# A change to a kernel

A Trainium2 kernel in raw Bass. Each change is traced through the code before it is run; then its result is given, and at the end why.

## The inputs

From the reference program:

~~~python
D_MODEL = 2048
BATCH = 1
SEQ = 512
DEPTH = 2
DEC_BATCH = 8
DEC_SEQ = 4
PAST_LEN = 4096
PAGE_SIZE = 128
PLE_DIM = 256
CONV_W = 4
EPS = 1e-6
N_EVEN = (DEPTH + 1) // 2
N_ODD = DEPTH // 2
DN_HEADS = 8
DN_DK = 128
DN_DV = 128
DN_W = DN_HEADS * DN_DV
DN_QKV = 2 * DN_HEADS * DN_DK + DN_W
DN_CHUNK = 64
GLA_HEADS = 4
GLA_DK = 128
GLA_DV = 256
GLA_KW = GLA_HEADS * GLA_DK
GLA_W = GLA_HEADS * GLA_DV
GLA_RANK = 16
GLA_GATE_NORM = 16.0
GLA_CHUNK = 16
AB_SIZES = (DN_QKV, DN_HEADS, DN_HEADS, DN_W, GLA_KW, GLA_KW, GLA_W, GLA_RANK, GLA_W)
AB_IN = sum(AB_SIZES)
AB_OUT = DN_W + GLA_W
SSD_HEADS = 16
SSD_HEADDIM = 64
SSD_W = SSD_HEADS * SSD_HEADDIM
SSD_GROUPS = 4
SSD_STATE = 64
SSD_XBC = SSD_W + 2 * SSD_GROUPS * SSD_STATE
SSD_CHUNK = 64
LRU_W = 1024
LRU_BLOCKS = 16
LRU_BS = LRU_W // LRU_BLOCKS
LRU_C = 8.0
CD_SIZES = (SSD_W, SSD_XBC, SSD_HEADS, LRU_W, LRU_W)
CD_IN = sum(CD_SIZES)
CD_OUT = SSD_W + LRU_W
kernel_name = 'hybrid_deltanet_gla_ssd_rglru_step'
~~~

The reference program's inputs, by name, type and shape:

~~~text
x_prompt: float32 [1, 512, 2048]
x_sample: float32 [8, 4, 2048]
state_dn: float32 [1, 8, 8, 128, 128]
state_dn_conv: float32 [1, 8, 3, 3072]
state_gla: float32 [1, 8, 4, 128, 256]
state_ssd: float32 [1, 8, 16, 64, 64]
state_ssd_conv: float32 [1, 8, 3, 1536]
state_lru: float32 [1, 8, 1024]
state_lru_conv: float32 [1, 8, 3, 1024]
p_prompt: float32 [2, 1, 512, 256]
p_sample: float32 [2, 8, 4, 256]
norm_g: float32 [2, 2048]
final_norm: float32 [2048]
ab_w_in: float32 [1, 2048, 7200]
dn_conv_w: float32 [1, 4, 3072]
dn_a_log: float32 [1, 8]
dn_dt_bias: float32 [1, 8]
dn_norm: float32 [1, 128]
gla_wa2: float32 [1, 16, 512]
gla_ba: float32 [1, 512]
gla_norm: float32 [1, 256]
ab_w_out: float32 [1, 2048, 2048]
cd_w_in: float32 [1, 2048, 4624]
ssd_conv_w: float32 [1, 4, 1536]
ssd_conv_b: float32 [1, 1536]
ssd_a_log: float32 [1, 16]
ssd_dt_bias: float32 [1, 16]
ssd_d: float32 [1, 16]
ssd_norm: float32 [1, 1024]
lru_conv_w: float32 [1, 4, 1024]
lru_conv_b: float32 [1, 1024]
lru_wa: float32 [1, 16, 64, 64]
lru_ba: float32 [1, 1024]
lru_wx: float32 [1, 16, 64, 64]
lru_bx: float32 [1, 1024]
lru_lambda: float32 [1, 1024]
cd_w_out: float32 [1, 2048, 2048]
ple_w_proj: float32 [2, 256, 2048]
ple_norm: float32 [2, 2048]
ple_w_gate: float32 [2, 2048, 2048]
~~~

## The kernel

This version passes the check below. Parts that the changes do not touch are left out, as marked.

~~~python
from contextlib import ExitStack
import concourse.bass as bass
from concourse import mybir
F32, F32R, BF16, U16 = mybir.dt.float32, mybir.dt.float32r, mybir.dt.bfloat16, mybir.dt.uint16
ALU = mybir.AluOpType
ACT = mybir.ActivationFunctionType
P = 128
D_MODEL, SEQ, NB, LS = 2048, 512, 8, 4
NS = NB * LS
T = SEQ + NS
NT = SEQ // P
KT = D_MODEL // P
# ... lines 13 to 15 left out
GLA_H, GLA_KW, GLA_W, GLA_R = 4, 512, 1024, 16
SSD_H, SSD_W, SSD_G, SSD_N = 16, 1024, 4, 64
SSD_XBC = SSD_W + 2 * SSD_G * SSD_N
LRU_W = 1024
TAPS = 4
HALF = T // 2
D0 = SEQ - HALF
# ... lines 23 to 72 left out
LEAD = {"dn": lambda h: 36 - 2 * max(0, h - 1), "gla": lambda h: (34, 28, 24, 20)[h], "bc": lambda _: 4,
        "ssd": lambda p: 30 - 2 * p, "lru": lambda j: (16, 14, 13, 12, 11, 10, 10, 10)[j]}
EARLY, LAST_GROUP = (14, 14), 22
PER_UNIT = {"dn_ln": 3, "dn_kb": 2, "dn_x": 6, "dn_tt": 6, "dn_u": 5, "dn_s": 4, "gl_at": 8, "gl_v": 2, "gl_o1": 2,
            "gl_snew": 2, "gl_um": 1, "gl_ed": 7, "gl_E": 7, "gl_qkt": 7, "gl_osq": 2, "sp_D": 2, "bc_b": 2,
            "bc_cb": 4, "tail_copied": 1, "nrm_ln": 1}
UNITS = [("ab_rows", 0)] + [("dn", h) for h in range(DN_H)] + [("gla", h) for h in range(GLA_H)] + [("ab_tail", 0)]
UNITS_CD = [("cd_rows", 0), ("bc", 0)] + [("ssd", p) for p in range(SSD_H // 2)] + \
           [("lru", j) for j in range(LRU_W // P)] + [("cd_tail", 0)]
def group_table():
    order, count = [], {}
    def add(unit, name, reader, value):
        order.append((unit, name, reader, value))
    def once(unit, name, reader):
        count[reader] = count.get(reader, 0) + 1
        add(unit, name, reader, count[reader])
    for t in range(NT + 1):
        if t == NT:
            once(("setup", 0), "pv", "in_copied")
        for i in range(2):
            once(("setup", 0), f"x{t}{i}", "in_copied")
    once(("norm", 0), "n", "nrm_ln")
    once(("setup", 0), "h0", "in_copied")
    once(("setup", 0), "h1", "in_copied")
    for unit in UNITS:
        kind, h = unit
        if kind == "ab_rows":
            once(unit, "c0", "rows_copied")
        if kind == "dn":
            for n, r, i in dn_groups():
                add(unit, n, r, PER_UNIT.get(r, 1) * h + i)
        if kind == "gla":
            for n, r, i in gla_groups(h):
                add(unit, n, r, PER_UNIT.get(r, 1) * h + i)
        if kind == "ab_tail":
            for i in range(3):
                once(unit, f"t{i}", "tail_copied")
    for layer in range(2):
        if layer:
            for unit in UNITS_CD:
                kind, h = unit
                if kind == "cd_rows":
                    once(unit, "eg", "rows_copied")
                    once(unit, "c0", "rows_copied")
                if kind == "bc":
                    add(unit, "bt", "bc_b", 1)
                    add(unit, "bts", "bc_b", 2)
                    for g in range(4):
                        add(unit, f"cb{g}", "bc_cb", g + 1)
                if kind == "ssd":
                    for n, r, i in ssd_groups(h):
                        add(unit, n, r, h // 2 + 1 if r == "sp_ln" else PER_UNIT.get(r, 1) * h + i)
                if kind == "lru":
                    add(unit, "r", "lr_r", h + 1)
                    add(unit, "i", "lr_i", h + 1)
                if kind == "cd_tail":
                    for i in range(3):
                        once(unit, f"t{i}", "tail_copied")
        once(("norm", 1 + 2 * layer), "n", "nrm_ln")
        for i in range(2):
            add(("gate", layer), f"p{i}", "p_lo", (KT + 2) * layer + i + 1)
        for c in range(KT):
            if layer and c:
                once(("gate", layer), f"y{c - 1}", "out_copied")
            once(("gate", layer), f"g{c}", "gate_read")
        once(("norm", 2 + 2 * layer), "n", "nrm_ln")
        if layer:
# ... lines 140 to 146 stand in the diff
dn_nwk y_smp dn_u dn_um dn_s dn_gs dn_snew dn_osq dn_o1 dn_rstd dn_y
gl_q gl_abs gl_m gl_l gl_G gl_eg gl_kd gl_kf gl_qg gl_ed gl_E gl_qkt gl_at gl_kend gl_v gl_s gl_um gl_gs gl_snew gl_osq
gl_o1 gl_ln gl_rstd gl_y
bc_conv bc_silu bc_b bc_cb
sp_conv sp_silu sp_D sp_ebc sp_A sp_v sp_um sp_s sp_gs sp_snew sp_i sp_o sp_y sp_sq pair_sum sp_ln sp_rstd sp_out
lr_conv lr_r lr_i lr_a lr_t lr_sq lr_hs lr_y
tail_copied tail_made sp_sel ssd_stored y_stored0 y_stored1 p_loaded p_hi p_lo wp_loaded0 wp_loaded1 gate_sig gate_read gate_done out_copied tok_rstd out_dve out_act out_smp""".split()
PARAM_ROWS = {
    "norm_g": (0, 0, 32), "final_norm": (0, 32, 16), "ple_norm": (0, 48, 32), "ssd_norm": (0, 80, 8),
    "dn_conv_w": (1, 0, 96), "gla_ba": (1, 96, 4), "dn_norm": (1, 100, 1), "gla_norm": (1, 101, 2),
    "ssd_conv_w": (2, 0, 48), "ssd_conv_b": (2, 48, 12), "lru_conv_w": (2, 60, 32), "lru_conv_b": (2, 92, 8),
    "lru_ba": (2, 100, 8), "lru_bx": (2, 108, 8), "lru_lambda": (2, 116, 8)}
PARAM_DMAS = len(PARAM_ROWS) + 7
ROW_DMAS = 7
def as_rows(ap):
    if len(ap.shape) == 1:
        return ap.rearrange("(c x) -> c x", x=P)
    if len(ap.shape) == 2:
        return ap.rearrange("l (c x) -> (l c) x", x=P)
    return ap.rearrange("l t (c x) -> (l t c) x", x=P)
def trunk(nc, I, O):
    with ExitStack() as ctx:
        def sb(name, shape, dt=F32):
            return ctx.enter_context(nc.sbuf_tensor(name, shape, dt))
        S = {n: ctx.enter_context(nc.semaphore("s_" + n)) for n in SEMS}
        psd = [ctx.enter_context(nc.psum_tensor(f"psd{i}", [P, 1024], F32)) for i in range(2)]
        psw = [ctx.enter_context(nc.psum_tensor(f"psw{i}", [P, 1024], F32)) for i in range(2)]
        xh, xl = sb("xh", [P, KT, T], F32R), sb("xl", [P, KT, T], F32R)
        arena = sb("arena", [P, KT * T])
        KH = KT // 2
        QH, NW = KT // 4, 6
        NQ = KT // QH
        w_raw = sb("w_raw", [P, NW, QH, P])
        w_hi, w_lo = sb("w_hi", [P, NW, QH, P], F32R), sb("w_lo", [P, NW, QH, P], F32R)
        with nc.sbuf_tensor("raws", [P, 6 * T], F32) as raws:
            pass
        rawsR = sb("rawsR", [P, 6 * T], F32R)
        with nc.sbuf_tensor("mix", [P, 5 * T], F32) as mix:
            pass
        mixR = sb("mixR", [P, 5 * T], F32R)
        stage = mix[:, 3 * T:5 * T].rearrange("p (e t) -> p e t", e=2)
        extra = sb("extra", [P, 4 * T])
        sbuf = sb("states", [P, 2048])
        hist = sb("hist", [P, 44, 36])
        smp = sb("smp", [P, 4, NB, TAPS - 1 + LS])
        pv = sb("pv", [P, 3 * P])
        cols = sb("cols", [P, NT + 1, P])
        rowG, rowB, rowlr = (mix[:, T * i:T * i + T] for i in range(3))
        ident, ones = sb("ident", [P, P]), sb("ones", [P, P])
        cb16 = sb("cb16", [P, 14 * P + P + P + 32 + T + 8 * 32 + 8], BF16)
        c32 = sb("c32", [P, 6 * 32 + 2 + 4], BF16)
        masks = sb("masks", [P, CUT + NS], BF16)
        sel = sb("sel", [P, 2, 4, 32])
        cst = sb("cst", [P, 8])
        egt = sb("egt", [P, SSD_H * 12 + 8])
        small = sb("small", [P, 64])
        selp = sb("selp", [P, P], F32R)
        rowR, onehot = sb("rowR", [P, T], F32R), sb("onehot", [P, 2, SSD_H], F32R)
        rstd = sb("rstd", [P, T])
        wa2 = sb("wa2", [P, GLA_KW])
        C32 = c32[:, 0:6 * 32].rearrange("p (l j) -> p l j", l=6)
        mine2, mine4 = c32[:, 6 * 32:6 * 32 + 2], c32[0:64, 6 * 32 + 2:6 * 32 + 6]
# ... lines 209 to 218 left out
        hD = nc.dram_tensor("hT_scratch", [KT, P, T], F32, kind="Internal").ap()
        def pvc(name, i, n=1):
            col, row, _ = PARAM_ROWS[name]
# ... lines 222 to 247 left out
        def hT(c):
            return arena[:, T * c:T * (c + 1)]
# ... lines 250 to 258 left out
        GROUPS = group_table()
        NO = {(u, n): i for i, (u, n, _, _) in enumerate(GROUPS)}
# ... lines 261 to 280 left out
        staged = {}
        for units in (UNITS, UNITS_CD):
            tiles = [d for u in units for part in "xvz" for d in RAW.get((u, part), []) if d not in DIRECT]
            for i, d in enumerate(tiles):
                staged[d] = i
        count = [0, 0]
        for d in sorted(staged):
            e = sum(count) % 2
            count[e] += 1
            staged[d] = (staged[d], e, 16 * count[e])
# ... lines 291 to 294 left out
        for d, t in enumerate(TILES):
# ... lines 296 to 299 left out
            elif d - 1 not in (first["out0"], first["out1"]):
# ... lines 301 to 317 left out
        LAST = (("gla", GLA_H - 1), ("lru", LRU_W // P - 1))
        target, early = {}, {}
        for ph, units, into in (("ab", UNITS, "out0"), ("cd", UNITS_CD, "out1")):
            last = SL * (ROWS[ph] + 1)
            for i, u in enumerate(units):
# ... lines 323 to 326 left out
                mine = [n for (v, n, _, _) in GROUPS if v == u]
# ... lines 328 to 337 left out
        mine = [n for (v, n, _, _) in GROUPS if v == LAST[0]]
        for j, n in enumerate(mine):
            here, ahead = (target[LAST[0], m] - first_slice("out0") for m in (n, mine[min(j + 1, len(mine) - 1)]))
            early[LAST[0], n] = (0, max(0, min(KT - 2, ahead + 3, here + SL - 1)))
# ... lines 342 to 357 left out
        for u in UNITS + UNITS_CD:
# ... lines 359 to 362 left out
            if u in (LAST[0], ("lru", LRU_W // P - 2), LAST[1]):
# ... lines 364 to 382 left out
        for u in UNITS + UNITS_CD:
            if u[0] in ("dn", "bc", "ssd", "lru"):
                smp_of[u] = max(smp_of.values(), default=0) + (2 if u[0] == "bc" else 1)
# ... lines 386 to 391 left out
        def y_sample(c):
            flat, i = (hist, c) if c < OUT_AT else (stage, c - OUT_AT)
# ... lines 394 to 406 left out
        def _(sp):
            def load_x(t):
                _, n = tok(t)
# ... lines 410 to 414 left out
            for q in range(NQ * len(TILES)):
                name, layer, starts, *_ = TILES[q // NQ]
# ... lines 417 to 429 left out
            for i, (flat, c0, c1) in enumerate(((hist, 0, P * OUT_AT), (stage, P * OUT_AT, D_MODEL))):
# ... lines 431 to 434 left out
        landed, count = [], [0] * NW
        for q in range(NQ * len(TILES)):
            count[q % NW] += 16 * len(TILES[q // NQ][2])
            landed.append(count[q % NW])
        @block.tensor
        def _(pe):
            at = [0]
            def dense_slice(n):
# ... lines 443 to 449 left out
                if head:
                    pe.wait_ge(S["x_hi"], KT * ph + k + 1)
                if k % QH == 0:
                    pe.wait_ge(S["lo_ready"], q + 1)
                out = psd[d % 2]
                for i, (w, x) in enumerate(((w_hi, xh), (w_lo, xh), (w_hi, xl))):
                    if head and i == 2:
                        pe.wait_ge(S["x_ready"], KT * ph + k + 1)
                    for half in range(2):
                        mm = pe.matmul(out[:, D0 + HALF * half:D0 + HALF * (half + 1)], w[:, r, k % QH, :],
# ... lines 460 to 466 left out
            def group(u, name):
# ... lines 468 to 470 left out
                if g >= 2:
                    _, _, reader, value = GROUPS[g - 2]
# ... lines 473 to 535 left out
            def norm(i):
                W = group(("norm", i), "n")
                pe.wait_ge(S["sq_added"], i + 1)
# ... lines 539 to 761 left out
            def ssd(p):
# ... lines 763 to 808 left out
                if p % 2:
                    W = group(u, "n")
                    pe.wait_ge(S["pair_sum"], GLA_H + p // 2 + 1)
                    all_tokens(W, ones[:, :], stage[:, 0, :], start=True, stop=True).then_inc(S["work_ready"], 1)
# ... lines 813 to 829 left out
            def y_transposes(c):
                W = group(("gate", 1), f"y{c}")
                pe.wait_ge(S["y_done"], c + 1)
                to_token_major(W, extra[:, T * (c % 2):T * (c % 2) + T]).then_inc(S["work_ready"], 1)
            def token_norm():
                W = group(("norm", 4), "n")
                pe.wait_ge(S["sq_summed"], 4 * (KT - 2))
                last = T * (2 + (KT - 1) % 2)
                for i, sums in enumerate((sbuf[:, T:2 * T], extra[:, last:last + T])):
                    if i:
                        pe.wait_ge(S["nrm_sq"], 4 * KT)
# ... lines 841 to 845 left out
            def gate(layer):
# ... lines 847 to 856 left out
                for c in range(KT):
# ... lines 858 to 862 left out
                    if c == 0:
                        _, _, reader, value = GROUPS[NO[u, "p1"]]
# ... lines 865 to 873 left out
            pe.wait_ge(S["dve_chain"], 1)
            for t in range(NT + 1):
                _, n = tok(t)
# ... lines 877 to 907 left out
            for u in UNITS:
                if u[0] == "ab_rows":
                    columns_of_rows(u)
                elif u[0] == "dn":
                    dn(u[1])
                elif u[0] == "gla":
# ... lines 914 to 922 left out
            for u in UNITS_CD:
# ... lines 924 to 929 left out
                elif u[0] == "bc":
                    bc()
                elif u[0] == "ssd":
                    ssd(u[1])
                elif u[0] == "lru":
# ... lines 935 to 944 left out
        def _(act):
            at, chained, stores, split, loaded = [0], [0], [0], [0, 0], [0, 0]
            def link(ins):
                chained[0] += 1
                ins.then_inc(S["act_chain"], 1)
                act.wait_ge(S["act_chain"], chained[0])
# ... lines 951 to 955 left out
            def store_tile(d):
                stores[0] = d + 1
                if d in staged:
                    i, e, n = staged[d]
                    act.wait_ge(S[f"dense_read{d % 2}"], d // 2 + 1)
                    act.dma_start(uT[i], stage[:, e, :]).then_inc(S[f"stage_stored{e}"], 16)
# ... lines 962 to 987 left out
            def square(i, c, before=None):
# ... lines 989 to 991 left out
                elif i:
# ... lines 993 to 995 left out
                if c >= 3:
                    act.wait_ge(S["sq_summed"], (KT - 2) * (i - 1) + c - 2)
                dst = sbuf[:, T:2 * T] if c == 0 else extra[:, T * (2 + c % 2):T * (3 + c % 2)]
                act.activation(dst, hT(c), ACT.Square).then_inc(S["nrm_sq"], 1)
            def norm(i):
                W = group(("norm", i), "n")
                rstd_of(W, rstd[:, :], 1.0 / D_MODEL, i + 1, S["nrm_rstd"], S["nrm_ln"])
            def hi_part(ph, c, y=None):
# ... lines 1004 to 1006 left out
                if src is None:
                    act.copy(xh[:, c, :], y).then_inc(S["x_hi"], 1)
                else:
                    act.mul(xh[:, c, :], hT(c), src[:, c:c + 1]).then_inc(S["x_hi"], 1)
# ... lines 1011 to 1019 left out
            def rows_ab():
# ... lines 1021 to 1023 left out
                act.wait_ge(S["h_stored"], 48)
# ... lines 1025 to 1052 left out
            def dn(h):
# ... lines 1054 to 1075 left out
                for n, _, _ in dn_groups()[5:21]:
# ... lines 1077 to 1093 left out
                act.wait_ge(S["z_loaded"], zloads[u])
                act.activation(z, z, ACT.Silu).then_inc(S["dn_z"], 1)
# ... lines 1096 to 1115 left out
            def gla(h):
# ... lines 1117 to 1142 left out
                if u == LAST[0]:
                    skip(u, "o0")
                act.wait_ge(S["z_loaded"], zloads[u])
                act.activation(raws[:, 4 * T:6 * T], raws[:, 4 * T:6 * T], ACT.Silu).then_inc(S["gl_z"], 1)
# ... lines 1147 to 1174 left out
            def ssd(p):
# ... lines 1176 to 1189 left out
                act.activation(raw_tile(u, "z"), raw_tile(u, "z"), ACT.Silu).then_inc(S["cd_z"], 1)
# ... lines 1191 to 1201 left out
                act.activation(stage[:, e, :], extra[:, 1024 + T * e:1024 + T * (e + 1)], ACT.Square).then_inc(S["sp_sq"], 1)
# ... lines 1203 to 1205 left out
            def lru(j):
# ... lines 1207 to 1218 left out
                if u != LAST[1]:
# ... lines 1220 to 1224 left out
                def gate_of(n):
                    fill(SL * (RAW[("lru", n), "z"][0] + 1) + 2)
                    act.wait_ge(*evicted(("lru", n), "z"))
                    act.activation(raw_tile(("lru", n), "z"), raw_tile(("lru", n), "z"), ACT.Silu).then_inc(S["cd_z"], 1)
                if u == LAST[1]:
# ... lines 1230 to 1235 left out
                elif not x_before_z(j):
# ... lines 1237 to 1246 left out
            def y_load(layer, k):
                nb = Y_BUFS[layer]
                if k == 0:
                    act.wait_ge(S["out_stored"], stored[LAST[0]] if layer == 0 else stored["lru", 6])
                if k == 3 and layer == 0:
                    act.wait_ge(S["gl_qkt"], 7 * GLA_H)
                if k >= nb:
                    act.wait_ge(S["x_ready"], KT * (1 + 3 * layer) + k - nb + 1)
# ... lines 1255 to 1258 left out
            def y_parts(layer, to):
                while split[layer] < to:
# ... lines 1261 to 1266 left out
                    elif layer == 0:
# ... lines 1268 to 1321 left out
            def y_copy(c):
                W = group(("gate", 1), f"y{c}")
                act.wait_ge(S["nrm_sq"], 3 * KT + c + 1)
                act.copy(hT(c)[:, 0:SEQ], W[:, 0:SEQ])
                act.copy(y_sample(c), W[0:NS, SEQ:SEQ + P]).then_inc(S["out_copied"], 1)
            def token_scales():
# ... lines 1328 to 1330 left out
                act.activation(token_rstd(NT, NS), W[0:NS, NT:NT + 1], ACT.Ln, bias=cst[0:NS, 0:1], scale=1.0 / D_MODEL)\
                   .then_inc(S["nrm_ln"], 1)
                act.wait_ge(S["nrm_ln"], 5)
# ... lines 1334 to 1342 left out
            act.wait_ge(S["dve_chain"], 1)
            act.wait_ge(S["pool_chain"], 1)
            u = ("setup", 0)
            for t in range(NT + 1):
                c0, n = tok(t)
                if t == NT:
# ... lines 1349 to 1351 left out
                    act.copy(pv[:, 2 * P:2 * P + 124], W[:, 2 * P:2 * P + 124]).then_inc(S["in_copied"], 1)
                for i in range(2):
                    W = group(u, f"x{t}{i}")
                    dst = arena[:, :].rearrange("p (c t) -> p c t", c=KT)[:, 8 * i:8 * i + 8, c0:c0 + n]
                    act.copy(dst, W[:, :].rearrange("p (c t) -> p c t", c=8)[:, :, 0:n]).then_inc(S["in_copied"], 1)
            split_hi(0)
            act.wait_ge(S["in_copied"], X_COPIED)
# ... lines 1359 to 1372 left out
            act.copy(hist[:, 0:24, 0:24], W[:, 0:768].rearrange("p (i r) -> p i r", i=24)[:, :, 0:24]).then_inc(S["in_copied"], 1)
            W = group(u, "h1")
            act.copy(hist[:, 24:36, 0:24], W[:, 0:288].rearrange("p (i r) -> p i r", i=12))
            act.copy(hist[:, 36:44, 0:32], W[:, 512:768].rearrange("p (i r) -> p i r", i=8)).then_inc(S["in_copied"], 1)
            for u in UNITS:
# ... lines 1378 to 1380 left out
                elif u[0] == "dn":
                    dn(u[1])
                elif u[0] == "gla":
# ... lines 1384 to 1395 left out
            for u in UNITS_CD:
                if u[0] == "cd_rows":
                    d = ROWS["cd"]
                    fill(SL * (d + 1) + 2)
                    act.wait_ge(S["h_stored"], 128)
# ... lines 1401 to 1409 left out
                elif u[0] == "bc":
                    bc()
                elif u[0] == "ssd":
                    ssd(u[1])
                elif u[0] == "lru":
# ... lines 1415 to 1425 left out
        def _(dve):
            at, chained, evac, split, used = [0], [0], [0], [0, 0], set()
            def go(ins):
                chained[0] += 1
                ins.then_inc(S["dve_chain"], 1)
            def wait_chain():
                dve.wait_ge(S["dve_chain"], chained[0])
# ... lines 1433 to 1439 left out
            def evacuate(d):
# ... lines 1441 to 1445 left out
                if d in DIRECT:
                    dst = raws[:, T * DIRECT[d]:T * DIRECT[d] + T]
                    u, part = TILES[d][4], TILES[d][5]
                    if u in CD:
                        m = CD.index(u)
                        assert m < 2 or (CD[m - 2], part) in used
                        if part == "x":
                            dve.wait_ge(S["x_read"], max(1, m))
                if d in staged:
                    _, e, n = staged[d]
                    dst = stage[:, e, :]
                    if n > 16:
                        dve.wait_ge(S[f"stage_stored{e}"], n - 16)
                if d in (first["ab"], first["cd"]):
                    dve.wait_ge(S["nrm_rstd"], 1 if d == first["ab"] else 3)
                dve.tensor_tensor(dst, psd[d % 2][:, D0:D0 + T], rstd[:, :], ALU.mult)\
# ... lines 1462 to 1484 left out
            def lo_part(ph, c, y=None):
                dve.wait_ge(S["x_hi"], KT * ph + c + 1)
                src = norm_scale(ph)
                if src is None:
                    dve.tensor_tensor(xl[:, c, :], y, xh[:, c, :].bitcast(F32), ALU.subtract).then_inc(S["x_ready"], 1)
                else:
                    dve.scalar_tensor_tensor(xl[:, c, :], hT(c), src[:, c:c + 1], xh[:, c, :].bitcast(F32), ALU.mult,
                                             ALU.subtract).then_inc(S["x_ready"], 1)
# ... lines 1493 to 1500 left out
            def token_scales():
                W = group(("gate", 1), f"y{KT - 1}")
                dve.wait_ge(S["nrm_sq"], 4 * KT)
                dve.tensor_copy(hT(KT - 1)[:, 0:SEQ], W[:, 0:SEQ])
# ... lines 1505 to 1512 left out
                for flat, n in ((hist, P * OUT_AT), (stage, P * (KT - OUT_AT))):
                    ys = flat[0:NS].rearrange("p a b -> p (a b)")[:, 0:n]
                    dve.tensor_scalar(ys, ys, token_rstd(NT, NS), None, ALU.mult).then_inc(S["out_smp"], 1)
            def conv_tap(tiles, tap, samples, wcol, bcol, dst, done, src=0):
                if tap:
                    wait_chain()
                for i in tiles:
# ... lines 1520 to 1528 left out
                    elif samples and tap == TAPS - 1 and i == tiles[-1]:
# ... lines 1530 to 1600 left out
            def rows_ab():
                base = SL * (ROWS["ab"] + 1) + 2
                fill(base)
                dve.wait_ge(S["h_stored"], 48)
# ... lines 1605 to 1623 left out
            def rows_cd():
                base = SL * (ROWS["cd"] + 1) + 2
                fill(base)
                dve.wait_ge(S["h_stored"], 128)
# ... lines 1628 to 1646 left out
            def dn(h):
# ... lines 1648 to 1693 left out
                if h == 0:
                    dve.wait_ge(S["h_stored"], 64)
# ... lines 1696 to 1761 left out
                dve.wait_ge(S["dn_z"], h + 1)
# ... lines 1763 to 1768 left out
            def gla(h):
# ... lines 1770 to 1845 left out
                for e in range(2):
                    W = group(u, f"o{e}")
                    dve.wait_ge(S["gl_osq"], 2 * h + e + 1)
                    dve.wait_ge(S["gl_z"], h + 1)
# ... lines 1850 to 1886 left out
            def ssd(p):
# ... lines 1888 to 1952 left out
                dve.wait_ge(S["cd_z"], p + 1)
                dve.tensor_tensor(y, t1, raw_tile(u, "z"), ALU.mult).then_inc(S["sp_y"], 1)
                used.add((u, "z"))
                if e2:
                    dve.wait_ge(S["sp_sq"], p + 1)
                    dve.tensor_tensor(stage[:, 0, :], stage[:, 0, :], stage[:, 1, :], ALU.add).then_inc(S["pair_sum"], 1)
# ... lines 1959 to 1969 left out
            def lru(j):
                u = ("lru", j)
                def conv_x(n):
                    used.add((("lru", n), "x"))
                    fill(SL * (RAW[("lru", n), "x"][0] + 1) + 2)
                    dve.wait_ge(*evicted(("lru", n)))
                    conv((0,), lambda i, w: pvc("lru_conv_w", 8 * w + n), lambda i: pvc("lru_conv_b", n),
                         lambda i: lru_slot(n, 0), smp_of["lru", n], S["lr_conv"], src=2 * (n % 2))
                if j == 0:
                    fill(target[u, "start"])
                    conv_x(0)
                x_first = x_before_z(j)
                skip(u, "r")
                skip(u, "i")
                if x_first:
                    conv_x(j + 1)
                if j:
                    free(("lru", j - 1))
                xc, y, ig, a, th, b, hs = (lru_slot(j, i) for i in range(7))
                dve.wait_ge(S["lr_a"], j + 1)
                go(dve.tensor_tensor(ig, ig, xc, ALU.mult))
                link(dve.tensor_tensor(b, a, a, ALU.mult))
                link(dve.scalar_tensor_tensor(b, b, 1.0, th, ALU.add, ALU.mult))
                dve.tensor_scalar(b, b, 1e-30, None, ALU.max).then_inc(S["lr_t"], 1)
                starts = a[:, SEQ:T].rearrange("p (b i) -> p b i", b=NB)[:, :, 0]
                bs = b[:, SEQ:T].rearrange("p (b i) -> p b i", b=NB)[:, :, 0]
                link(dve.tensor_tensor(small[:, 32:40], starts, hist[:, 36 + j, 24:32], ALU.mult))
                go(dve.memset(a[:, 0:1], 0.0))
                go(dve.memset(starts, 0.0))
                if u != LAST[1]:
                    fill(lru_middle(j))
                    if not x_first:
                        conv_x(j + 1)
                else:
                    y_parts(1, 4)
                dve.wait_ge(S["lr_sq"], j + 1)
                link(dve.tensor_tensor(b, b, ig, ALU.mult))
                link(dve.tensor_tensor(bs, bs, small[:, 32:40], ALU.add))
                dve.tensor_tensor_scan(hs, a, b, 0.0, ALU.mult, ALU.add).then_inc(S["lr_hs"], 1)
                def gated(n):
                    dve.wait_ge(S["lr_hs"], n + 1)
                    fill(SL * (RAW[("lru", n), "z"][0] + 1) + 2)
                    dve.wait_ge(S["cd_z"], SSD_H // 2 + n + 1)
                    dve.tensor_tensor(lru_slot(n, 1), lru_slot(n, 6), raw_tile(("lru", n), "z"), ALU.mult).then_inc(S["lr_y"], 1)
                    used.add((("lru", n), "z"))
                if u == LAST[1]:
                    gated(j - 1)
                    y_parts(1, 6)
                    fill(first_slice("out1") + 2)
                    y_parts(1, 11)
                    gated(j)
                    y_parts(1, KT - 2)
                elif not x_first:
                    gated(j)
            def y_parts(layer, to):
                while split[layer] < to:
                    k = split[layer]
                    lo_part(1 + 3 * layer, k, y_source(layer, k))
                    split[layer] += 1
            def out_proj(layer):
                for c in range(KT):
                    d = first[f"out{layer}"] + c
                    if c < KT - 1:
                        fill(SL * (d + 1))
# ... lines 2034 to 2042 stand in the diff
            def proj_lo(layer, c):
                dve.wait_ge(S["p_hi"], (KT + 2) * layer + c + 3)
                dve.tensor_tensor(wp_lo[:, c % 2], wp[:, c % 2], wp_hi[:, c % 2].bitcast(F32), ALU.subtract)\
                   .then_inc(S["p_lo"], 1)
            def gate(layer):
                u = ("gate", layer)
                for c in range(KT):
                    d = first[f"gate{layer}"] + c
                    if c < KT - 1 or layer:
                        fill(SL * (d + 1))
                    else:
                        last_tile(3)
                    dve.wait_ge(S["slice_done"], SL * (d + 1))
                    if c == 0:
                        dve.wait_ge(S["nrm_rstd"], 2 * layer + 2)
                    else:
                        dve.wait_ge(S["gate_done"], KT * layer + c)
                    e = extra[:, T * (c % 2):T * (c % 2) + T]
                    if layer and c >= 2:
                        dve.wait_ge(S["work_ready"], NO[u, f"y{c - 2}"] + 1)
                    dve.tensor_tensor(e, psd[d % 2][:, D0:D0 + T], rstd[:, :], ALU.mult)\
                       .then_inc(S[f"dense_read{d % 2}"], 1)
                    if c == 0:
                        group(u, "p1")
                        for i in range(2):
                            dve.wait_ge(S["p_hi"], (KT + 2) * layer + i + 1)
                            dve.tensor_tensor(p_lo[:, i, :], psw[NO[u, f"p{i}"] % 2][:, 0:T], p_hi[:, i, :].bitcast(F32),
                                              ALU.subtract).then_inc(S["p_lo"], 1)
                        proj_lo(layer, 0)
                    W = group(u, f"g{c}")
                    dve.wait_ge(S["gate_sig"], KT * layer + c + 1)
                    dve.tensor_tensor(e, e, W[:, WT], ALU.mult).then_inc(S["gate_read"], 1)
                    dve.wait_ge(S["gate_read"], KT * layer + c + 1)
                    dve.tensor_tensor(hT(c), hT(c), e, ALU.add).then_inc(S["gate_done"], 1)
                    if c + 1 < KT:
                        proj_lo(layer, c + 1)
                    if layer:
                        dve.wait_ge(S["gate_done"], KT + c + 1)
                        dve.tensor_scalar(e, hT(c), pvc("final_norm", c), None, ALU.mult).then_inc(S["y_done"], 1)
                if layer == 0:
                    dve.wait_ge(S["gate_done"], KT)
                    lo_part(3, KT - 1)
            dve.memset(ones[:, :], 1.0)
            dve.memset(cst[:, 0:1], EPS)
            go(dve.memset(cst[:, 1:2], 1.0))
            go(dve.memset(rowR[:, :].bitcast(F32), 0.0))
            go(dve.memset(onehot[:, :, :].bitcast(F32), 0.0))
            wait_chain()
            dve.wait_ge(S["consts_loaded"], 16)
            for base in range(0, P, 32):
                go(dve.tensor_copy(onehot[base:base + SSD_H, base // 64, :], ident[base:base + SSD_H, base:base + SSD_H]))
            dve.wait_ge(S["pool_chain"], 1)
            def square_sum(t, i):
                _, n = tok(t)
                x = [src[0:n, 4 * P * (i - c0 // 4):4 * P * (i - c0 // 4) + 4 * P] for src, c0, c1 in x_parts(t)
                     if c0 <= 4 * i < c1][0]
                at_s = 4 * t + i
                link(dve.tensor_tensor_reduce(rstd[0:n, 0:4 * P], x, x, 1.0, 0.0, ALU.mult, ALU.add,
                                              small[0:n, at_s:at_s + 1]))
            for t in range(NT):
                dve.wait_ge(S[f"xy_loaded{t}"], 16 * len(x_parts(t)))
                for i in range(4):
# ... lines 2105 to 2107 left out
            for c in range(KT):
# ... lines 2109 to 2115 left out
                if c == 12:
# ... lines 2117 to 2121 left out
                    dve.tensor_scalar(small[:, 41:42], cst[:, 1:2], 1.0, None, ALU.mult).then_inc(S["sq_added"], 1)
# ... lines 2123 to 2145 left out
            for u in UNITS:
# ... lines 2147 to 2149 left out
                elif u[0] == "dn":
                    dn(u[1])
                elif u[0] == "gla":
# ... lines 2153 to 2157 left out
            for u in UNITS_CD:
# ... lines 2159 to 2162 left out
                elif u[0] == "bc":
                    bc()
                elif u[0] == "ssd":
                    ssd(u[1])
                elif u[0] == "lru":
# ... lines 2168 to 2174 left out
        def _(pool):
            chained, reads = [0], [0]
            def link(ins):
                chained[0] += 1
                ins.then_inc(S["pool_chain"], 1)
                pool.wait_ge(S["pool_chain"], chained[0])
            def load_raws(u, part="x"):
                tiles = RAW[u, part]
                n, at = len(tiles), sum(len(RAW.get((u, p), [])) for p in "xvz"["xvz".index(part)::-1][1:])
                for e in range(2):
                    last = [staged[d][2] for d in tiles if staged[d][1] == e]
                    if last:
                        pool.wait_ge(S[f"stage_stored{e}"], last[-1])
                i = staged[tiles[0]][0]
# ... lines 2189 to 2202 left out
                        ins.then_inc(S["smp_ready"], 1)
                    else:
                        link(ins)
                for i in range(n):
                    x = raws[:, T * (src + i):T * (src + i) + T]
                    if tile(i) < 36:
                        tails(x, tile(i), 1 if u[0] in ("bc", "ssd") and i == n - 1 else 0)
            def tails(x, tile, last):
                link(pool.tensor_copy(hist[:, tile, 0:3], x[:, SEQ - 3:SEQ]))
                ins = pool.tensor_copy(hist[:, tile, 3:27].rearrange("p (b r) -> p b r", b=NB),
                                       x[:, SEQ:T].rearrange("p (b s) -> p b s", b=NB)[:, :, 1:])
                if last:
                    reads[0] += 1
                    ins.then_inc(S["x_read"], 1)
                    pool.wait_ge(S["x_read"], reads[0])
                else:
                    link(ins)
            pool.memset(selp[:, :].bitcast(F32), 0.0)
            pool.memset(small[:, :], 0.0)
            link(pool.memset(hist[:, :, :], 0.0))
            for name, (col, row, n) in PARAM_ROWS.items():
                pool.dma_start(cols[row:row + n, col, :], as_rows(I[name])).then_inc(S["params_loaded"], 16)
            pool.wait_ge(S["in_copied"], X_COPIED)
            arena3 = arena[:, :].rearrange("p (c t) -> p c t", c=KT)
            def store_h(q):
                pool.dma_start(hD[4 * q:4 * q + 4].rearrange("c p t -> p c t"), arena3[:, 4 * q:4 * q + 4])\
                    .then_inc(S["h_stored"], 16)
            for q in range(3):
                store_h(q)
            pool.wait_ge(S["sq_added"], 1)
            dnc = I["state_dn_conv"][0].rearrange("b r c -> (b r) c")
            for dst, c0 in ((raws[0:24, 3 * T:3 * T + 1536], 0), (sbuf[0:24, 0:1024], 1536), (extra[0:24, SSD_XBC:SSD_XBC + 512], 2560)):
                pool.dma_start(dst, dnc[:, c0:c0 + dst.shape[1]]).then_inc(S["params_loaded"], 16)
            pool.dma_start(extra[0:24, 0:SSD_XBC], I["state_ssd_conv"][0].rearrange("b r c -> (b r) c"))\
                .then_inc(S["params_loaded"], 16)
            pool.dma_start(sbuf[0:24, 1024:2048], I["state_lru_conv"][0].rearrange("b r c -> (b r) c"))\
                .then_inc(S["params_loaded"], 16)
            pool.dma_start(sbuf[24:32, 1024:2048], I["state_lru"][0]).then_inc(S["params_loaded"], 16)
            pool.dma_start(cb16[:, :], I["cb"]).then_inc(S["params_loaded"], 16)
            pool.dma_start(small[0:DN_H, 0:1], I["dn_dt_bias"].rearrange("a h -> h a"), allow_slow_non_contiguous=True).then_inc(S["rows_loaded"], 16)
            pool.dma_start(small[0:DN_H, 1:2], I["dn_a_log"].rearrange("a h -> h a"), allow_slow_non_contiguous=True).then_inc(S["rows_loaded"], 16)
            pool.dma_start(small[0:SSD_H, 10:11], I["ssd_dt_bias"].rearrange("a h -> h a"), allow_slow_non_contiguous=True).then_inc(S["rows_loaded"], 16)
            pool.dma_start(small[0:SSD_H, 11:12], I["ssd_a_log"].rearrange("a h -> h a"), allow_slow_non_contiguous=True).then_inc(S["rows_loaded"], 16)
            for e in range(2):
                pool.dma_start(egt[64 * e:64 * e + 64, SSD_H * 12:SSD_H * 12 + 8],
                               I["ssd_d"].rearrange("a (p e) -> e a p", e=2)[e].partition_broadcast(64), allow_slow_non_contiguous=True)\
                    .then_inc(S["rows_loaded"], 16)
            pool.dma_start(wa2[64:64 + GLA_R, :], I["gla_wa2"][0]).then_inc(S["rows_loaded"], 16)
            pool.wait_ge(S["h_stored"], 48)
            store_h(3)
            def add_square(i, c):
                acc = sbuf[:, T:2 * T]
                pool.wait_ge(S["nrm_sq"], KT * (i - 1) + c + 1)
                if c > 1:
                    pool.wait_ge(S["sq_summed"], (KT - 2) * (i - 1) + c - 1)
                pool.tensor_tensor(acc, acc, extra[:, T * (2 + c % 2):T * (3 + c % 2)], ALU.add)\
                    .then_inc(S["sq_summed"] if c < KT - 1 else S["sq_added"], 1)
            def norm(i):
                if i % 2:
                    for c in range(1, KT):
                        add_square(i, c)
            def load_h(layer):
# ... lines 2265 to 2271 stand in the diff
                wp = raws[:, 2368:2880].rearrange("p (s k n) -> p s k n", s=2, k=2)
                pool.dma_start(ptok[:, 0:NT, :], I["p_prompt"][layer, 0].rearrange("(t p) c -> p t c", p=P))\
                    .then_inc(S["p_loaded"], 16)
                pool.dma_start(ptok[0:NS, NT, :], I["p_sample"][layer].rearrange("b s c -> (b s) c")).then_inc(S["p_loaded"], 16)
                for c in range(KT):
                    if c >= 2:
                        pool.wait_ge(S["gate_read"], KT * layer + c - 1)
                        pool.wait_ge(S["p_lo"], (KT + 2) * layer + c + 1)
                    pool.dma_start(wp[:, c % 2], I["ple_w_proj"][layer, :, P * c:P * c + P]
                                   .rearrange("(k p) n -> p k n", p=P)).then_inc(S[f"wp_loaded{c % 2}"], 16)
                    if c >= 3:
                        add_square(2 * layer + 2, c - 2)
                    if layer == 0 and c % 4 == 1 and c > 4:
                        pool.wait_ge(S["gate_done"], c - 1)
                        store_h(c // 4 - 1)
                add_square(2 * layer + 2, KT - 2)
                if layer == 0:
                    add_square(2, KT - 1)
            def dn(h):
                u = ("dn", h)
                if h == 0:
                    pool.wait_ge(S["in_copied"], X_COPIED + 2)
                    sample_rows(u, 3, lambda i: 8 * i + h)
                load_raws(u, "z")
                pool.wait_ge(S["out_stored"], stored[u])
                pool.dma_start(sbuf[:, 0:1024].rearrange("p (b e) -> p b e", b=NB),
                               I["state_dn"][0, :, h].rearrange("b d e -> d b e")).then_inc(S["s_loaded"], 16)
                pool.wait_ge(S["s_loaded"], sloads[u])
                pool.wait_ge(S["dn_at"], h + 1)
                ge = slot(5)[:, SEQ:T].rearrange("p (b i) -> p b i", b=NB)[:, :, LS - 1:LS].broadcast_to([P, NB, P])
                pool.tensor_tensor(sbuf[:, 1024:2048].rearrange("p (b e) -> p b e", b=NB),
                                   sbuf[:, 0:1024].rearrange("p (b e) -> p b e", b=NB), ge, ALU.mult).then_inc(S["dn_gs"], 1)
                if h + 1 < DN_H:
                    load_raws(("dn", h + 1))
                    sample_rows(("dn", h + 1), 3, lambda i: 8 * i + h + 1)
                else:
                    load_raws(("gla", 0))
                pool.wait_ge(S["dn_snew"], h + 1)
                pool.dma_start(O["dn_s"][0, :, h].rearrange("b d e -> d b e"),
                               sbuf[:, 1024:2048].rearrange("p (b e) -> p b e", b=NB)).then_inc(S["out_stored"], 16)
                pool.wait_ge(S["dn_s"], 4 * h + 4)
                pool.dma_start(O["dn_p"][0, 0, h], extra[:, 640 + 384:640 + 512]).then_inc(S["out_stored"], 16)
                pool.wait_ge(S["dn_y"], h + 1)
                pool.dma_start(yT[h], slot(9)).then_inc(S["out_stored"], 16)
            def gla(h):
                u = ("gla", h)
                if h:
                    pool.wait_ge(S["gl_o1"], 2 * h)
                load_raws(u, "v")
                pool.wait_ge(S["out_stored"], stored[u])
                Sb = sbuf[:, :].rearrange("p (b e) -> p b e", b=NB)
                pool.dma_start(Sb, I["state_gla"][0, :, h].rearrange("b d e -> d b e")).then_inc(S["s_loaded"], 16)
                load_raws(u, "z")
                pool.wait_ge(S["s_loaded"], sloads[u])
                pool.wait_ge(S["gl_eg"], h + 1)
                pool.wait_ge(S["work_ready"], NO[u, "ys"] + 1)
                ge = slot(4)[:, SEQ:T].rearrange("p (b i) -> p b i", b=NB)[:, :, LS - 1:LS].broadcast_to([P, NB, 256])
# ... lines 2329 to 2334 stand in the diff
                if u == LAST[0]:
                    return
                pool.wait_ge(S["gl_y"], h + 1)
                pool.dma_start(yT[8 + 2 * h:10 + 2 * h].rearrange("c p t -> p c t"),
                               slot(9, 2).rearrange("p (c t) -> p c t", c=2)).then_inc(S["out_stored"], 16)
            def ssd(p):
                u = ("ssd", p)
                pb = SSD_N * (p // 2 % 2)
                hp = slice(pb, pb + SSD_N)
                if p:
                    pool.wait_ge(S["sp_ebc"], p)
                else:
                    pool.wait_ge(S["bc_conv"], 2)
                    sample_rows(u, 1, lambda i: 24)
                for base in (0, 32):
                    ins = pool.tensor_copy(selp[base:base + SSD_H, :].rearrange("p (h e) -> p h e", h=2),
                                           ident[base:base + SSD_H, base + 2 * p:base + 2 * p + 2].unsqueeze(2)
                                           .broadcast_to([SSD_H, 2, SSD_N]))
                    if base:
                        ins.then_inc(S["sp_sel"], 1)
                        pool.wait_ge(S["sp_sel"], p + 1)
                    else:
                        link(ins)
                pool.wait_ge(S["out_stored"], stored[u])
                if p:
                    pool.wait_ge(S["sp_y"], p)
                Sin = sbuf[hp, 0:1024].rearrange("p (b h e) -> p b h e", b=NB, h=2)
                for i in range(2):
                    pool.dma_start(Sin[:, :, i, :], I["state_ssd"][0, :, 2 * p + i].rearrange("b n e -> n b e"))\
                        .then_inc(S["s_loaded"], 16)
                pool.wait_ge(S["sp_conv"], p + 1)
                if p + 1 < SSD_H // 2:
                    sample_rows(("ssd", p + 1), 1, lambda i: 24 + p + 1, src=2 * ((p + 1) % 2))
                else:
                    sample_rows(("lru", 0), 1, lambda i: 36)
                    pool.wait_ge(S["smp_ready"], smp_of["lru", 0])
                pool.wait_ge(S["s_loaded"], sloads[u])
                Sn = sbuf[hp, 1024:2048].rearrange("p (b h e) -> p b h e", b=NB, h=2)
                for i in range(2):
                    eg = egt[hp, 12 * (2 * p + i) + 4:12 * (2 * p + i) + 12].unsqueeze(2).broadcast_to([SSD_N, NB, SSD_N])
                    ins = pool.tensor_tensor(Sn[:, :, i, :], Sin[:, :, i, :], eg, ALU.mult)
                    if i:
                        ins.then_inc(S["sp_gs"], 1)
                    else:
                        link(ins)
                pool.wait_ge(S["sp_snew"], p + 1)
                for i in range(2):
                    pool.dma_start(O["ssd_s"][0, :, 2 * p + i].rearrange("b n e -> n b e"), Sn[:, :, i, :])\
                        .then_inc(S["ssd_stored"], 16)
                pool.wait_ge(S["sp_s"], p + 1)
                pool.dma_start(O["ssd_p"][0, 0, 2 * p:2 * p + 2].rearrange("h n e -> n h e"),
                               arena[hp, 8000 + 512:8000 + 640].rearrange("p (h e) -> p h e", h=2)).then_inc(S["out_stored"], 16)
                pool.wait_ge(S["ssd_stored"], 32 * (p + 1))
                if p % 2:
                    pool.wait_ge(S["sp_out"], p // 2 + 1)
                    pool.dma_start(yT[p - 1:p + 1].rearrange("c p t -> p c t"),
                                   extra[:, 1024:1024 + 2 * T].rearrange("p (c t) -> p c t", c=2)).then_inc(S["out_stored"], 16)
            def load_blocks(j):
                bd = wa2[:, 256 * (j % 2):256 * (j % 2) + 256].rearrange("p (i n) -> p i n", i=2)
                for i, name in enumerate(("lru_wa", "lru_wx")):
                    for b in range(2):
                        pool.dma_start(bd[64 * b:64 * b + 64, i, 64 * b:64 * b + 64], I[name][0, 2 * j + b])\
# ... lines 2397 to 2413 left out
            for u in UNITS:
                if u[0] == "dn":
                    dn(u[1])
                elif u[0] == "gla":
                    gla(u[1])
                elif u[0] == "ab_tail":
# ... lines 2420 to 2433 left out
            for u in UNITS_CD:
# ... lines 2435 to 2437 left out
                elif u[0] == "ssd":
# ... lines 2439 to 2442 left out
                elif u[0] == "lru":
                    lru(u[1])
                elif u[0] == "cd_tail":
# ... lines 2446 to 2466 left out
            pool.wait_ge(S["h_stored"], 128)
# ... lines 2468 to 2502 left out
def kernel(**inputs):
# ... lines 2504 to 2517 left out
    return tuple(r.results[0][f"out_{name}_dram"] for name, _ in _OUTS)
~~~

## The check

Each version is built for the chip and then run in the instruction-level simulator with its race detector on. The run must end, and the outputs must be finite and agree with the reference within bounds. A version can fail by a data race, a semaphore race, a deadlock, NaN or inf, wrong values, a read of memory that it has not written, or a refusal by the build. The simulator fills memory that was never written with NaN and refuses most reads of bytes that still belong to an earlier tile.

## Change 1, to the kernel above

~~~diff
--- before.py
+++ after.py
@@ -140,7 +140,7 @@
             once(("gate", layer), f"y{KT - 1}", "out_copied")
     return order
 SEMS = """w_landed0 w_landed1 w_landed2 w_landed3 w_landed4 w_landed5 hi_ready lo_ready slice_done dense_read0 dense_read1 stage_stored0 stage_stored1
-act_chain dve_chain pool_chain work_ready in_copied nrm_sq nrm_ln nrm_rstd x_hi x_ready y_done h_loaded0 h_loaded1 h_loaded2 h_loaded3 z_loaded dn_z gl_z cd_z x_read sq_added sq_summed
+act_chain dve_chain pool_chain work_ready in_copied nrm_sq nrm_ln nrm_rstd x_hi x_ready y_done h_first h_loaded0 h_loaded1 h_loaded2 h_loaded3 z_loaded dn_z gl_z cd_z x_read sq_added sq_summed
 consts_loaded params_loaded rows_loaded xy_loaded0 xy_loaded1 xy_loaded2 xy_loaded3 xy_loaded4 xy_loaded5 h_stored
 rows_copied rows_act rows_dve rows_ready rows_split eg_rows u_loaded v_loaded s_loaded out_stored
 smp_ready dn_conv dn_silu dn_sq dn_ln dn_rs dn_eg dn_kb dn_D dn_at dn_tt1 dn_qkt dn_kend dn_bv dn_x dn_tt
@@ -2034,9 +2034,11 @@
                     else:
                         last_tile(2 + 3 * layer)
                     dve.wait_ge(S["slice_done"], tile_end(d))
-                    if c % 4 == 0:
+                    if layer == 0 and c < 2:
+                        dve.wait_ge(S["h_first"], 16)
+                    elif c % 4 == 0 or c == 2:
                         dve.wait_ge(S[f"h_loaded{c // 4}"], 16 * (layer + 1))
-                    dve.tensor_tensor(hT(c), hT(c), psd[d % 2][:, D0:D0 + T], ALU.add)\
+                    dve.tensor_tensor(hT(c), stage[:, c, :] if layer == 0 and c < 2 else hT(c), psd[d % 2][:, D0:D0 + T], ALU.add)\
                        .then_inc(S[f"dense_read{d % 2}"], 1)
                 lo_part(2 + 3 * layer, KT - 1)
                 fill(first_slice(f"gate{layer}"))
@@ -2265,7 +2267,8 @@
                 pool.wait_ge(S["out_stored"], stored["ab_tail", 0] if layer == 0 else stored["cd_tail", 0])
                 pool.wait_ge(S["x_ready"], KT * (2 + 3 * layer))
                 for q in range(4):
-                    pool.dma_start(arena3[:, 4 * q:4 * q + 4], hD[4 * q:4 * q + 4].rearrange("c p t -> p c t"))\
+                    c = 2 if layer == 0 and q == 0 else 4 * q
+                    pool.dma_start(arena3[:, c:4 * q + 4], hD[c:4 * q + 4].rearrange("c p t -> p c t"))\
                         .then_inc(S[f"h_loaded{q}"], 16)
             def load_p(layer):
                 ptok = raws[:, 0:1280].rearrange("p (t c) -> p t c", t=NT + 1)
@@ -2329,6 +2332,11 @@
                 pool.tensor_tensor(Sb, Sb, ge, ALU.mult).then_inc(S["gl_gs"], 1)
                 if h + 1 < GLA_H:
                     load_raws(("gla", h + 1))
+                if u == LAST[0]:
+                    for e in range(2):
+                        pool.wait_ge(S[f"stage_stored{e}"], 16 * count[e])
+                    pool.wait_ge(S["h_stored"], 64)
+                    pool.dma_start(stage, hD[0:2].rearrange("c p t -> p c t")).then_inc(S["h_first"], 16)
                 pool.wait_ge(S["gl_snew"], 2 * h + 2)
                 pool.dma_start(O["gla_s"][0, :, h].rearrange("b d e -> d b e"), Sb).then_inc(S["out_stored"], 16)
                 pool.dma_start(O["gla_p"][0, 0, h], extra[:, 768:1024]).then_inc(S["out_stored"], 16)
~~~

### Trace

1. Hunks in order.
 - SEMS gains `h_first`.
 - `out_proj` on the Vector queue: for layer 0 and c < 2 the wait becomes `h_first` >= 16 and the first addend becomes `stage[:, c, :]`. A wait on `h_loaded0` is added at c == 2.
 - `load_h` on the Pool queue: layer 0, q == 0 now loads `arena3[:, 2:4]` from `hD[2:4]`.
 - `gla` on the Pool queue, only for u == `LAST[0]` = ("gla", 3): two waits on `stage_stored0` and `stage_stored1` at `16 * count[e]`, a wait on `h_stored` at 64, and a DMA of `hD[0:2]` into `stage` that raises `h_first` by 16.

2. The semaphore table. Is there room for one more? The printed names come to about 156 with `h_first`, against the 256 on the core in the Trainium skill's overview, of which some are reserved. `h_first` is spelled alike in the list, the wait and the DMA. It has one producer, one DMA adding 16, and its waits are for 16, so no other DMA's partial completions could satisfy them.

3. `out_proj`, waits by c.
 - Layer 0, c = 0 and 1: wait `h_first` >= 16.
 - Layer 0, c = 2: the `elif` holds through `c == 2`, so it waits `h_loaded0` >= 16. The load of columns 2 and 3 raises exactly that. c = 3 follows on the same queue.
 - Layer 0, c = 4, 8, 12: `h_loaded1`, `h_loaded2`, `h_loaded3` at 16.
 - Layer 1, c = 0: the first branch is false and c % 4 == 0, so `h_loaded0` >= 32. c = 1 follows on the same queue, and the wait at c = 2 repeats the value already met.
 The counts agree with `load_h`: each `h_loaded{q}` still gets 16 per layer.

4. `out_proj`, operands. `stage` is `mix[:, 3 * T:5 * T]` seen as [128, 2, 544], so `stage[:, c, :]` is [128, 544] for c = 0, 1, the same shape as `hT(c)` and `psd[d % 2][:, D0:D0 + T]`. All are F32. There is one SBUF input and one PSUM input, which respects the PSUM page's limit of one PSUM tensor input for a Vector instruction. The result goes to `hT(c)`, which is written in full, so the missing load of columns 0 and 1 leaves no unwritten bytes there.

5. `load_h`, shapes. Layer 0, q = 0: `arena3[:, 2:4]` and `hD[2:4]` rearranged are both [128, 2, 544]. For q = 1 to 3 and for all of layer 1, c = 4q and the old slices stand.

6. The new DMA's own shape: `stage` is [128, 2, 544] and `hD[0:2].rearrange("c p t -> p c t")` is the same, both F32. The bytes of hD come from `store_h`: three calls at first, then `store_h(3)`, 64 in total, so `h_stored` >= 64 covers `hD[0:2]`. All four are issued by Pool well before the first unit, so that wait can be met.

7. The waits on `stage_stored`. Which `count` does `16 * count[e]` read? In `trunk`, the name is bound first as `count = [0, 0]`, where each staged tile does `count[e] += 1` and records `16 * count[e]` as the level after its store. The new code has the form of that bookkeeping. Further down, in the same function scope and before `@block.tensor`, stands `landed, count = [], [0] * NW`, followed by `count[q % NW] += 16 * len(TILES[q // NQ][2])`. Does the pool function have a `count` of its own? Its first line is `chained, reads = [0], [0]`, and `gla(h)` in the printed parts binds none. `group_table`'s `count` belongs to another function. A closure reads the enclosing name as it stands when the body runs, and the pool body comes after the rebinding whether the decorator runs it at once or at block exit. So `count[0]` and `count[1]` are totals of weight-landing increments, already multiplied by 16.

8. Sizes. KT = 16, QH = 4, so NQ = 4, and NW = 6. The weight tiles include at least 16 for each of `out0`, `out1`, `gate0`, `gate1`, since those loops use `first[...] + c` for c up to 15. That is 64 tiles before any projection input. AB_IN = 7200 columns and CD_IN = 4624 columns give about 56 and 36 tiles more. With about 156 tiles there are about 624 trips of q, about 104 per slot, each adding at least 16 for a single start: `count[0]` is about 1664. The wait is then for about 26,600. From the 64 output and gate tiles alone, 256 trips give at least 42 per slot, so `count[e]` is at least 672 and the wait at least 10,752.

9. Can `stage_stored0` ever reach that? It rises by 16 per staged tile, in `store_tile`: `act.dma_start(uT[i], stage[:, e, :]).then_inc(S[f"stage_stored{e}"], 16)`. Staged tiles are projection tiles only, alternating over two slots, at most about 47 per slot, so at most about 752 at the end of the whole kernel. No other printed increment exists. 752 is below even the 10,752 lower bound, so the first wait of e = 0 never passes.

10. A cross-check on the intended list: even the earlier `[0, 0]` list totals both phases, since `staged` is filled from `(UNITS, UNITS_CD)`. Whether any second-phase tile escapes `DIRECT` stands in lines left out. It does not matter to step 9.

11. Following the stall. Pool stands at that wait inside `gla(3)`. The DMA into `stage` is never issued, so `h_first` stays 0. The `gla_s` and `gla_p` stores behind it are not issued either. `load_h(0)` is later on the same Pool queue and never runs. The Vector queue, when it gets to `out_proj(0)` c = 0, waits `h_first` >= 16. Activation's `y_load(0, 0)` waits `out_stored` at `stored[LAST[0]]`; the exact value's line is left out, but the Vector wait alone is enough. Nothing other than Pool raises `h_first`, so the kernel cannot end.

12. The remaining places. Would the DMA race with other users of `mix`, or the early write of `hT(0)` with arena users that `load_h`'s waits formerly held off? The slot definitions are in left-out lines, so that stays open. It cannot come up first: the DMA is behind the wait that never passes, and the write of `hT(0)` is behind `h_first`. Earlier work up to `gla(3)` is unchanged by the diff.

13. Weighing. Shapes, operands and `h_loaded` counts hold. The fault is certain on every schedule: the Pool wait reads a rebound `count` and asks for a level that `stage_stored0` cannot attain. No race on the changed accesses can precede it, and the build has no printed reason to refuse. The forecast is a hang in the last GLA unit.

Verdict before the run: it deadlocks (chance of passing: 3 in 100).

### Result

The version deadlocked.

~~~text
DeadlockException: Deadlock detected!
simulate(): machine quiescent with 5 timeline(s) still parked — deadlock:
  Core 0: PL is stuck at I-30950 (EventSemaphore, just before kernel.py:2339): s_stage_stored0 (Sem111) is 432 and must be >= 27904. Everything found on this core that adds to it has run; ACT I-23680 (DMACopy, kernel.py:961) is the last in program order.
  Core 0: DVE is stuck at I-28145 (EventSemaphore, just before kernel.py:2041): s_slice_done (Sem108) is 940 and must be >= 942. PE I-10775 (Matmult, kernel.py:459) would add 1, but comes 30 instructions after I-10741, where PE is stuck; 1587 more instructions would add to it.
  Core 0: SP is stuck at I-552 (DMACopy, kernel.py:422): s_lo_ready (Sem107) is 237 and must be >= 238. DVE I-28148 (TensorTensor, kernel.py:1438) would add 1, but comes 2 instructions after I-28145, where DVE is stuck; 394 more instructions would add to it.
  Core 0: ACT is stuck at I-23710 (EventSemaphore, just before kernel.py:1244): s_work_ready (Sem116) is 371 and must be >= 372. PE I-10749 (Matmult, kernel.py:828) would add 1, but comes 8 instructions after I-10741, where PE is stuck; 161 more instructions would add to it.
  Core 0: PE is stuck at I-10741 (EventSemaphore, just before kernel.py:828): s_tail_made (Sem238) is 0 and must be >= 1. PL I-30955 (Memset, kernel.py:2428) would add 1, but comes 4 instructions after I-30950, where PL is stuck; 1 more instruction would add to it.
~~~

## Trying a fix

Step 7 found it: Pool's `16 * count[e]` reads the rebound weight counts, hence 27904 (16 times 1744) against a final `s_stage_stored0` of 432. The wait must ask for the staged totals; `staged` still holds them, whatever later happens to the name `count`.

~~~diff
--- before.py
+++ after.py
@@ -2335,5 +2335,5 @@
                 if u == LAST[0]:
                     for e in range(2):
-                        pool.wait_ge(S[f"stage_stored{e}"], 16 * count[e])
+                        pool.wait_ge(S[f"stage_stored{e}"], max(n for _, f, n in staged.values() if f == e))
                     pool.wait_ge(S["h_stored"], 64)
                     pool.dma_start(stage, hD[0:2].rearrange("c p t -> p c t")).then_inc(S["h_first"], 16)
~~~

Each wait becomes the level after the last staged store of its half: 432 for half 0, which the run already reached, and likely an equally reached level for half 1. Pool then loads `stage` and moves on to `tail_made`. The risk was hidden by the stall: a left-out user of `stage` during the last GLA unit, or of the first arena columns during the tail, could race with the new load or the earlier write. Chance of passing: 64 in 100.

The patched version passed the check.

The run confirms that Pool gets past both waits and that no race, hang or wrong value follows in the simulator; the patched version was not run on a chip. The patch cures the fault: each wait now takes the highest level recorded for its half of `stage`, and the early load stays. It gives up no part of the change. The forecast's possible left-out users of `stage` caused no failure.

## Why change 1 failed

The rule comes from Python and the printed code: a closure reads the enclosing name as it stands when the closure runs, so a level taken from a reused name need not be the level that the semaphore's increments add up to. Before the change the printed waits on `stage_stored` took their levels from `staged`, which keeps the recorded numbers. A chip would hang too, by inference: the unreachable level is fixed in the program, and the Trainium skill's page on debugging hangs lists unsatisfiable semaphore waits as a cause.

The trace in hindsight. Steps 7 to 9 decided it: the rebinding, then a wait of at least 10,752 against at most about 752. The recount holds: 256 trips over six slots give at least 42, then 672, then 10,752. The estimates of about 1664 and 26,600 turned out as 1744 and 27904; 752 was a loose ceiling over the real 432.

Step 11 is incomplete: DVE stopped at `slice_done` in `out_proj`, before `h_first`, through the `tail_made` wait on PE, whose raising instruction on Pool stands in left-out lines. Step 7 rested partly on unseen Pool lines not binding `count`; 27904 bears that out. Step 10's doubt is settled for slot 0: no store beyond 432 exists. Step 12's doubt about races on `stage` and `hT(0)` is answered by the patched version in the simulator only.

To carry over. When an added wait takes its level from a Python variable of an enclosing scope, find what that name holds when the closure runs, later updates included. Then check that the resulting level is the one after the increments that the wait is meant to count, and that all of these can run before the wait passes.
